# A change to a kernel

A Trainium2 kernel in raw Bass. Each change is traced through the code before it is run; then its result is given, and at the end why.

## The inputs

From the reference program:

~~~python
D_MODEL = 2048
BATCH = 1
SEQ = 256
DEPTH = 1
N_META = 16
BLOCK_Q = 128
ROPE_THETA = 500000.0
EPS = 1e-6
N_DIFF_HEADS = 8
DIFF_HEAD_DIM = 64
DIFF_V_DIM = 2 * DIFF_HEAD_DIM
DIFF_ROT_DIM = DIFF_HEAD_DIM // 4
N_FOX_HEADS = 8
FOX_HEAD_DIM = 128
N_BRANCH = 2
DIFF_QK_W = N_DIFF_HEADS * 2 * DIFF_HEAD_DIM
DIFF_V_W = N_DIFF_HEADS * DIFF_V_DIM
FOX_W = N_FOX_HEADS * FOX_HEAD_DIM
W_IN_SPLITS = (DIFF_QK_W, DIFF_QK_W, DIFF_V_W, FOX_W, FOX_W, FOX_W, N_FOX_HEADS, D_MODEL, D_MODEL)
W_IN_COLS = sum(W_IN_SPLITS)
PEER_HEADS = 8
PEER_N_KEYS = 128
PEER_N_EXPERTS = PEER_N_KEYS * PEER_N_KEYS
PEER_KEY_DIM = 128
PEER_HALF = PEER_KEY_DIM // 2
PEER_TOPK = 16
PEER_CHUNK = 128
kernel_name = 'hybrid_diff_fox_peer_meta'
_drawn_inputs = setup_inputs
def setup_inputs(seed: int = 0) -> dict:
    key = jax.random.key(seed)
    ks = jax.random.split(key, 24)
    f32 = jnp.float32
    nrm = lambda k, shape, sc: jax.random.normal(k, shape, f32) * sc
    L_ = DEPTH
    return {
        'x': nrm(ks[0], (BATCH, SEQ, D_MODEL), 1.0),
        'meta_tokens': nrm(ks[1], (N_META, D_MODEL), 1.0),
        'norm_mix_g': 1.0 + nrm(ks[2], (L_, D_MODEL), 0.02),
        'w_in': nrm(ks[3], (L_, D_MODEL, W_IN_COLS), D_MODEL ** -0.5),
        'b_forget': 2.0 + nrm(ks[4], (L_, N_FOX_HEADS), 0.5),
        'b_gate': nrm(ks[5], (L_, N_BRANCH, D_MODEL), 0.02),
        'diff_q_norm_g': 1.0 + nrm(ks[6], (L_, DIFF_HEAD_DIM), 0.02),
        'diff_k_norm_g': 1.0 + nrm(ks[7], (L_, DIFF_HEAD_DIM), 0.02),
        'fox_q_norm_g': 1.0 + nrm(ks[8], (L_, FOX_HEAD_DIM), 0.02),
        'fox_k_norm_g': 1.0 + nrm(ks[9], (L_, FOX_HEAD_DIM), 0.02),
        'lambda_q1': nrm(ks[10], (L_, DIFF_HEAD_DIM), 0.1),
        'lambda_k1': nrm(ks[11], (L_, DIFF_HEAD_DIM), 0.1),
        'lambda_q2': nrm(ks[12], (L_, DIFF_HEAD_DIM), 0.1),
        'lambda_k2': nrm(ks[13], (L_, DIFF_HEAD_DIM), 0.1),
        'diff_subln_g': 1.0 + nrm(ks[14], (L_, DIFF_V_DIM), 0.02),
        'w_branch_diff': nrm(ks[15], (L_, DIFF_V_W, D_MODEL), DIFF_V_W ** -0.5),
        'w_branch_fox': nrm(ks[16], (L_, FOX_W, D_MODEL), FOX_W ** -0.5),
        'w_out': nrm(ks[17], (L_, D_MODEL, D_MODEL), D_MODEL ** -0.5),
        'norm_peer_g': 1.0 + nrm(ks[18], (L_, D_MODEL), 0.02),
        'peer_w_query': nrm(ks[19], (L_, D_MODEL, PEER_HEADS * PEER_KEY_DIM), D_MODEL ** -0.5),
        'peer_sub_keys': nrm(ks[20], (L_, PEER_HEADS, 2, PEER_N_KEYS, PEER_HALF), PEER_HALF ** -0.5),
        'peer_expert_u': nrm(ks[21], (L_, PEER_N_EXPERTS, D_MODEL), D_MODEL ** -0.5),
        'peer_expert_v': nrm(ks[22], (L_, PEER_N_EXPERTS, D_MODEL), PEER_HEADS ** -0.5),
    }
def setup_inputs(seed=0):
    import zlib
    import numpy as np
    out = dict(_drawn_inputs(seed))
    spreads = {}
    factors = {'b_gate': 5.61,
     'diff_q_norm_g': 3.004,
     'diff_k_norm_g': 3.153,
     'fox_q_norm_g': 17.527,
     'fox_k_norm_g': 18.597,
     'lambda_q1': 6.328,
     'diff_subln_g': 9.302,
     'norm_peer_g': 11.389}
    for name, (base, spread) in spreads.items():
        noise = np.random.default_rng([zlib.crc32(name.encode()), seed]).standard_normal(out[name].shape)
        drawn = base * np.exp(spread * noise) if base else spread * noise
        out[name] = __import__('jax').numpy.asarray(drawn.astype(out[name].dtype))
    for name, factor in factors.items():
        out[name] = (out[name] * factor).astype(out[name].dtype)
    return out
~~~

## The kernel

This version passes the check below. Parts that the changes do not touch are left out, as marked.

~~~python
import numpy as np
from contextlib import ExitStack
import concourse.bass as bass
from concourse import mybir
F32 = mybir.dt.float32
F32R = mybir.dt.float32r
U32 = mybir.dt.uint32
BF16 = mybir.dt.bfloat16
ACT = mybir.ActivationFunctionType
ALU = mybir.AluOpType
AX = mybir.AxisListType
ds = bass.ds
P = 128
D = 2048
KC = D // P
META = 16
T = 256
L = META + T
HEADS = 8
PER_HEAD = 10
NK = 128
# ... lines 22 to 30 left out
HALF = 1024
# ... lines 32 to 34 left out
B_BRANCH, B_OUT, B_QUERY, B_U, B_V = KC, KC, HEADS, NK, NK
# ... lines 36 to 39 left out
F_V = F_U + B_U
BLOCKS = F_V + B_V
PIECES = [(0, 2), (2, 4), (4, 8), (8, 12), (12, 16)]
STARTS = {a: n for n, (a, b) in enumerate(PIECES)}
QK_AT = {"dq": (0, T), "dk": (T, L), "fq": (T + L, T), "fk": (2 * T + L, L)}
QK_W = 2 * (T + L)
PAIRS = (0, 2, 6, 7, 8, 9)
# ... lines 47 to 53 stand in the diff
          ("g_sub", 1), ("b_forget", 1), ("lambdas", 256), ("w_forget", KC * HEADS), ("sub_keys", HEADS * NK)]
def columns(table):
    at, out = 0, {}
    for name, w in table:
        out[name] = (at, w)
        at += w
    return out, at
def shape_constants():
    at, width = columns(CONSTS)
    c = np.zeros((P, width), np.float32)
    def put(name, v):
        a, w = at[name]
        c[:, a:a + w] = v
    rot = 16
    inv = (np.float32(500000.0) ** (-np.arange(0, rot, 2, dtype=np.float32) / np.float32(rot))).astype(np.float32)
# ... lines 69 to 81 stand in the diff
    put("mask", np.concatenate([np.where(k[:, :n] <= q + META + b * P, 0.0, NEG) for b, n in enumerate(KEYS)], 1))
    bd = np.zeros((P, P), np.float32)
    bd[:64, :64] = bd[64:, 64:] = 1.0 / 64
# ... lines 85 to 91 stand in the diff
    put("coef", np.stack([np.where(dense, NK * TD, 1), np.where(dense, TD, NK)], 2).reshape(P, 4))
    put("iota16", np.arange(TOPK)[None, :])
    put("eps", EPS)
    put("one", 1.0)
    put("rows01", [[1, 0, 0], [0, 1, -1]] + [[0, 0, 0]] * (P - 2))
    return c
def spread(ap, dim, n):
# ... lines 99 to 103 left out
        self.eng, self.sem, self.base, self.n = eng, sem, 0, 0
    def link(self, ins, before_max=False):
        self.n += 1
        ins.then_inc(self.sem, 1)
        self.eng.wait_ge(self.sem, self.base + self.n)
        if before_max:
            self.stand(self.n)
# ... lines 111 to 119 left out
def hybrid_layer(nc, stream, u_cols, u_rows, v_rows, x_t, params, consts, h1_rows, gates_at, out):
    with ExitStack() as ctx:
        def sb(name, cols, dt=F32):
            return ctx.enter_context(nc.sbuf_tensor(name, [P, cols], dt))
        def sem(name):
            return ctx.enter_context(nc.semaphore(name))
        arena = sb("arena", NK * T)
# ... lines 127 to 130 left out
        small = sb("small", 1472)
        psum = ctx.enter_context(nc.psum_tensor("psum", [P, 8 * 512], F32))
        def bank(b, a=0, w=512):
            return psum[:, b * 512 + a:b * 512 + a + w]
        class Region:
            def __init__(self, a, b):
                self.a, self.b, self.first = a, b, a
            def take(self, w):
                a = self.a
                self.a += w
                assert self.a <= self.b, (self.a, self.b)
                return arena[:, a:a + w]
            def again(self):
                return Region(self.first, self.b)
            def sub(self, w):
                a = self.a
                self.take(w)
                return Region(a, a + w)
        MID = NK * T // 2
        low, high = Region(0, MID), Region(MID, NK * T)
        c_at, c_w = columns(CONSTS)
        p_at, p_w = columns(PARAMS)
        xT = low.take(KC * L).rearrange("p (k t) -> p k t", k=KC)
        r_gates = low.sub(2 * KC * T)
        p_sb = low.take(p_w)
        scal = low.take(16)
        r_low = low.sub(MID - low.a)
        r_work = high.sub(NK * T - MID - c_w - 2 * HEADS * T)
        r_o = high.sub(2 * HEADS * T)
        c_sb = high.take(c_w)
        C = {n: c_sb[:, a:a + w] for n, (a, w) in c_at.items()}
        C.update({n: p_sb[:, a:a + w] for n, (a, w) in p_at.items()})
        wf = C["w_forget"].rearrange("p (k h) -> p k h", k=KC)
        neg_lam = scal[:, 0:1]
        gates = r_gates.again().take(2 * KC * T).rearrange("p (g t) -> p g t", g=2 * KC)
        oT = r_o.again().take(2 * HEADS * T).rearrange("p (h j t) -> p h j t", h=HEADS, j=2)
        w0 = r_work.again()
        hn = w0.take(KC * L).rearrange("p (k t) -> p k t", k=KC)
        rstd0 = w0.take(L)
        fg = [w0.take(L) for _ in range(4)]
        lam_t = w0.take(64)
        sums = [small[:, n * L:(n + 1) * L] for n in range(4)]
        wf_hi, wf_lo = (whi[:, 3 * HALF + n * P:3 * HALF + (n + 1) * P] for n in range(2))
        w1 = r_work.again()
        qk_raw = w1.take(QK_W)
        qk_sq = w1.take(QK_W)
        qk_std = w1.take(QK_W)
        qk = w1.take(QK_W)
# ... lines 179 to 191 stand in the diff
        merged = w2.take(KC * T).rearrange("p (k t) -> p k t", k=KC)
        h1T = w2.take(KC * T).rearrange("p (k t) -> p k t", k=KC)
        br = [w2.take(T) for _ in range(2)]
        h2 = merged
        rows = r_o.again().take(2 * D)
        w3 = r_gates.again()
        h2_sq = w3.take(KC * T).rearrange("p (k t) -> p k t", k=KC)
        rstd2 = w3.take(T)
        qT = w3.take(HEADS * T).rearrange("p (h t) -> p h t", h=HEADS)
        st = Region(NK * TD - 8 * TD - 4 * HEADS * NK, NK * TD - 8 * TD).take(4 * HEADS * NK).rearrange(
            "p (h b c n) -> p h b c n", h=HEADS, b=2, c=2)
        late = Region(NK * TD - 8 * TD, NK * TD)
# ... lines 204 to 211 left out
        last_chunk = Region(NK * TD - TD, NK * TD)
        picks = [last_chunk.take(2 * TOPK) if h < HEADS - 2 else small[:, 1400 + (h - 6) * 2 * TOPK:1400 + (h - 5) * 2 * TOPK]
                 for h in range(HEADS)]
        pick_at, pick_gate = [t[:, 0:TOPK] for t in picks], [t[:, TOPK:] for t in picks]
        keep = small[:, 1080:1400]
        sparse_row, sparse_gate, dense_at, dense_gate, dots = (keep[:, n * ROWS:(n + 1) * ROWS] for n in range(5))
        sparse, dense = (keep[:, 2 * n * ROWS:2 * (n + 1) * ROWS].rearrange("p (z m) -> p z m", z=2) for n in range(2))
        sc = small[:, 0:2 * NK].rearrange("p (c n) -> p c n", c=2)
        sc_left = small[:, 256:256 + 2 * NK].rearrange("p (c n) -> p c n", c=2)
        cand, cand_left = small[:, 512:768], small[:, 768:1024]
        eq = small[:, 512:1024].rearrange("p (k c m) -> p k c m", k=TOPK, c=2)
        few = small[:, 1024:1024 + TOPK + 6]
# ... lines 224 to 229 left out
        top = Region(NK * TD, NK * T)
        got = [top.take(D) for _ in range(RING)]
        acc = got[2]
        x_rows = psum[:, 4 * 512:4 * 512 + D]
        x_twice = h1T[:, 0:KC // 2, :].rearrange("p k t -> p (k t)").rearrange("p (k r t) -> p k r t", r=2, t=TS)
        slots = [raw[:, 0:D], raw[:, D:2 * D], top.take(D)]
        gate_in = [small[:, 2 * n * TD:2 * (n + 1) * TD] for n in range(2)]
        zeros = r_low.again()
        zeros.take(HEADS * L)
        zeros = zeros.take(P)
        W = arena[:, 0:NK * TD].rearrange("p (c t) -> p c t", c=NK)
# ... lines 241 to 275 left out
        def score_bank(h, c):
            return bank(2 + c, h % 2 * 2 * NK, 2 * NK)
# ... lines 278 to 292 left out
        dve_s, act_s = sem("vector_chain"), sem("scalar_chain")
        head_ms, head_std, head_normed = sem("head_mean_square"), sem("head_std"), sem("head_normed")
        rot_done, roped = sem("rope_swapped"), sem("roped")
        cum_fixed, scored, masked, exped = sem("cum_rows_fixed"), sem("scored"), sem("masked"), sem("exponentials")
        prob_ready, vt_done, v_ready = sem("probabilities"), sem("v_transposed"), sem("v_ready")
        pt_done, pt_ready, pv_done, o_ready = sem("p_transposed"), sem("p_ready"), sem("pv_done"), sem("heads_out")
        sig_done, key_scores, scores_sb = sem("sigmoids"), sem("head_key_scores"), sem("head_scores_in_sbuf")
# ... lines 300 to 305 stand in the diff
        row_in, row_used = [sem(f"expert_rows_in{n}") for n in range(RING)], sem("expert_rows_used")
        low_part = sem("x_lo_products")
        dots_act, acc_zero = sem("sparse_gelu"), sem("accumulator_zeroed")
        acc_moved, sparse_out, low_sb, res_sb, tail_moved = (
            sem("accumulator_moved"), sem("sparse_rows_summed"), sem("low_rows_in_sbuf"), sem("high_rows_in_sbuf"),
            [sem(f"low_rows_moved{n}") for n in range(2)])
        scattered = [sem(f"gates_scattered{b}") for b in range(2)]
# ... lines 313 to 319 left out
        def hi_half(act, base, k):
            s = k % 4
            act.wait_ge(landed[s], base * 4 + 16 * (k // 4 + 1))
            nc.scalar.activation(whi[:, s * HALF:(s + 1) * HALF], raw[:, s * HALF:(s + 1) * HALF],
                                 ACT.Copy).then_inc(hi_done, 1)
# ... lines 325 to 329 left out
        def hi_block(act, b):
            act.wait_ge(block_landed[b % 3], 16 * (b // 3 + (b % 3 == 2)))
            nc.scalar.activation(whi[:, b % 2 * D:(b % 2 + 1) * D], slots[b % 3], ACT.Copy).then_inc(hi_done, 2)
        def lo_block(dve, b):
            dve.wait_ge(hi_done, 2 * F_U + 2 * b + 2)
            dve.wait_ge(half_done, 2 * F_U + 2 * b - 2)
            halves = [t.rearrange("p (z n) -> p z n", z=2) for t in (slots[b % 3], f(whi[:, b % 2 * D:(b % 2 + 1) * D]))]
            nc.vector.tensor_tensor(lows[b % 2], *halves, ALU.subtract).then_inc(lo_done, 2)
        @block.sync
        def _(sp):
# ... lines 340 to 384 left out
            sp.dma_start(h1_low, h1_rows[:, 0:D]).then_inc(rows_back[0], 16)
            sp.wait_ge(lo_done, 2 * BLOCKS - 2)
            sp.dma_start(h1_high, h1_rows[:, D:2 * D]).then_inc(rows_back[1], 16)
            sp.wait_ge(row_used, 2 * ROWS)
            sp.dma_start(res[TS:P, :], acc[0:TS, :]).then_inc(acc_moved, 16)
# ... lines 390 to 401 left out
        def _(pe):
            mm = nc.tensor.matmul
            def mul_half(base, k, acc, hi, lo, start, stop, split={}):
                s = k % 4
                pe.wait_ge(hi_done, base + k + 1)
                for c in range(8):
# ... lines 408 to 410 left out
                    mm(acc, w, hi[c], start=start and c == 0, stop=False)
                    mm(acc, w, lo[c], start=False, stop=False)
                pe.wait_ge(lo_done, base + k + 1)
                s = k % 2
                for c in range(8):
                    last = mm(acc, wlo[:, s * HALF + c * P:s * HALF + (c + 1) * P], hi[c],
                              start=False, stop=stop and c == 7)
                last.then_inc(half_done, 1)
            def pair_half(base, k, b, both, hi, start, stop, split={}):
                s = k % 4
                pe.wait_ge(hi_done, base + k + 1)
                for c in range(8):
                    if c in split:
                        pe.wait_ge(split_lo, split[c])
                    mm(bank(b), whi[:, s * HALF + c * P:s * HALF + (c + 1) * P], both[c], start=start and c == 0, stop=False)
                pe.wait_ge(lo_done, base + k + 1)
                s = k % 2
                for c in range(8):
                    last = mm(bank(b, 0, T), wlo[:, s * HALF + c * P:s * HALF + (c + 1) * P], hi[c],
                              start=False, stop=stop and c == 7)
                last.then_inc(half_done, 1)
            def pair_block(base, k, b_free, b, both, hi, split=None):
                pe.wait_ge(bank_free, b_free)
                first, second = {}, {}
                if split is not None:
                    first, second = ({a - c: split + n + 1 for n, (a, _) in enumerate(PIECES) if c <= a < c + 8}
# ... lines 437 to 439 left out
            def mul_block(base, k, b_free, acc, hi, lo, split=None):
# ... lines 441 to 445 left out
                mul_half(base, k, acc, hi[0:8], lo[0:8], True, False, first)
                mul_half(base, k + 1, acc, hi[8:16], lo[8:16], False, True, second)
            pe.wait_ge(first_loaded, 16)
            for n in range(4):
                pe.wait_ge(sums_done, n + 1)
                last = mm(bank(7, 0, L), C["mean2048"], sums[n], start=n == 0, stop=n == 3)
            last.then_inc(ms_done, 1)
            pe.wait_ge(wf_rest, 1)
            for k in range(KC):
                if k in STARTS:
                    pe.wait_ge(split_lo, STARTS[k] + 1)
                for n, (w, x) in enumerate(((wf_hi, xhi), (wf_hi, xlo), (wf_lo, xhi))):
                    last = mm(psum[0:HEADS, 6 * 512:6 * 512 + L], w[:, k * HEADS:(k + 1) * HEADS], x[:, k, :],
# ... lines 459 to 462 left out
            qg = ([x_both[:, k, :, META:L] for k in range(KC)], [xhi[:, k, META:L] for k in range(KC)])
            with pe.Fori(0, HEADS) as i:
                def piece(name, a=0, w=None):
                    at, n = QK_AT[name]
                    return qk[:, at + a:at + (n if w is None else a + w)]
# ... lines 468 to 470 left out
                for p in range(PER_HEAD):
                    wide = p in (1, 3, 4, 5)
                    if wide:
                        mul_block(i * 20, 2 * p, i * PER_HEAD + p + 1, bank(p % 2, 0, L), *kv)
                    else:
                        pair_block(i * 20, 2 * p, i * PER_HEAD + p + 1, p % 2, *qg)
                    if p == 2:
                        pe.wait_ge(bank_free, i * PER_HEAD + 4)
                        pe.wait_ge(o_ready, i * 2 + 1)
# ... lines 480 to 488 stand in the diff
                    if p == 5:
                        pe.wait_ge(roped, i + 1)
                        for c, b in enumerate((3, 6)):
                            r = slice(64 * c, 64 * c + 64)
                            for n, keys in enumerate(KEYS):
                                last = mm(bank(b, n * KEYS[0], keys), piece("dq", n * P, P)[r], piece("dk", 0, keys)[r],
                                          start=True, stop=True)
                        last.then_inc(scored, 1)
                    if p == 6:
                        pe.wait_ge(head_normed, i * 2 + 2)
                        pe.wait_ge(cum_fixed, i + 1)
# ... lines 500 to 506 stand in the diff
                        pe.wait_ge(bank_free, i * PER_HEAD + p + 2)
                        nc.tensor.transpose(psum[0:META, b * 512:b * 512 + P], vT[j][:, 0:META], C["ident"])
                        for n in range(2):
                            last = nc.tensor.transpose(bank(b, P + n * P, P), vT[j][:, META + n * P:META + (n + 1) * P],
                                                       C["ident"])
                        last.then_inc(vt_done, 1)
                    if p in (7, 8):
# ... lines 514 to 516 left out
                        for n in range(2):
                            a = n * KEYS[0]
                            nc.tensor.transpose(psum[0:META, b * 512 + n * P:b * 512 + (n + 1) * P],
                                                src[:, a:a + META], C["ident"])
                            nc.tensor.transpose(bank(b, T + n * P, P), src[:, a + META:a + META + P], C["ident"])
                        if j == 0:
                            pe.wait_ge(v_ready, i * 2 + 1)
                        last = nc.tensor.transpose(bank(7, 384, P) if j == 0 else bank(6, 0, P),
                                                   src[:, KEYS[0] + META + P:SC_W], C["ident"])
                        last.then_inc(pt_done, 1)
                    if p in (8, 9):
                        j = p - 8
                        pe.wait_ge(pt_ready, i * 2 + j + 1)
                        pe.wait_ge(o_ready, i * 2 + j + 1)
# ... lines 531 to 537 stand in the diff
            hi, both = [yhi[:, k, :] for k in range(KC)], [y_both[:, k] for k in range(KC)]
            def branch_block(i, q, split):
                pe.wait_ge(bank_free, i * 2 + (F_BRANCH + q + 1))
                base = i * 4 + 2 * F_BRANCH
                pair_half(base, 2 * q, 2 + q % 2, both[0:8], hi[0:8], True, True, split[0])
                pair_half(base, 2 * q + 1, q % 2, both[8:16], hi[8:16], True, True, split[1])
            branch_block(0, 0, ({0: 6, 2: 7, 4: 8}, {0: 9, 4: 10}))
# ... lines 545 to 548 left out
            def h1_square(k, n, start, stop):
                pe.wait_ge(sq_done, n)
                return mm(bank(7, 0, T), C["mean2048"], h2_sq[:, ds(k, 1), :].rearrange("p a t -> p (a t)"),
# ... lines 552 to 560 left out
            def h1_to_rows(b, at, first, end):
                for k in range(first, end):
                    last = nc.tensor.transpose(bank(at, (k - first) * P, P), h1T[:, k, b * P:(b + 1) * P], C["ident"])
# ... lines 564 to 571 left out
            def head_scores(h):
# ... lines 573 to 575 left out
                for b in range(2):
                    for c in range(2):
                        r = slice(64 * c, 64 * c + 64)
                        last = mm(score_bank(h, c)[:, b * NK:(b + 1) * NK], qT[r, h, b * P:(b + 1) * P],
                                  C["sub_keys"][r, h * NK:(h + 1) * NK], start=True, stop=True)
                last.then_inc(key_scores, 1)
            for q in range(B_QUERY):
# ... lines 583 to 588 left out
                if q == 1:
                    for k in range(KC):
                        last = nc.tensor.transpose(bank(4, k * P, P), x_twice[:, k].rearrange("p r t -> p (r t)"), C["ident"])
# ... lines 592 to 594 left out
            def expert_block(base, b, q):
                hi_w, at = whi[:, q % 2 * D:(q % 2 + 1) * D], U_BANKS[q]
# ... lines 597 to 601 left out
                for c in range(KC):
                    mm(bank(at, 0, 2 * TD), hi_w[:, c * P:(c + 1) * P], z_all[:, :, c, 0:TD // TS, :], start=c == 0, stop=False)
                pe.wait_ge(lo_done, base * 2 + 2 * b + 2)
                for c in range(KC):
                    last = mm(bank(at, 0, TD), low(q, c), zhi[:, c, 0:TD // TS, :], start=False, stop=c == KC - 1)
# ... lines 607 to 614 left out
            def value_block(base, c, first):
                q = c % 2
                hi_w = whi[:, q * D:(q + 1) * D]
                def part(b, j, at, weights, low_part, begin, end):
                    for n in range(2):
                        src = lows[q][:, j, n * 512:(n + 1) * 512] if low_part else hi_w[:, (2 * j + n) * 512:(2 * j + n + 1) * 512]
                        last = mm(at[:, (b * 4 + j * 2 + n) * 512:(b * 4 + j * 2 + n + 1) * 512], weights, src,
# ... lines 622 to 627 left out
                part(0, 0, psum, Whi[q][:, 0:P], False, first, False)
                if first:
                    pe.wait_ge(bank_free, 2 + F_V)
                part(0, 1, psum, Whi[q][:, 0:P], False, first, False)
# ... lines 632 to 634 left out
                for j in range(2):
                    part(0, j, psum, Wlo[q][:, 0:P], False, False, False)
                    part(1, j, psum, Wboth[q], False, first, False)
                pe.wait_ge(lo_done, base * 2 + 2 * F_V + 2 * c + 2)
                for j in range(2):
                    part(1, j, psum[0:TS, :], Whi[q][:, P:TD], True, False, True)
                    part(0, j, psum, Whi[q][:, 0:P], True, False, True).then_inc(half_done, 1)
# ... lines 642 to 647 left out
        def _(act):
# ... lines 649 to 660 left out
            A(wf_hi, C["w_forget"], ACT.Copy).then_inc(wf_split, 1)
# ... lines 662 to 664 left out
            for a, b in PIECES:
                act.wait_ge(normed, b)
                A(xhi[:, a:b, :], hn[:, a:b, :], ACT.Copy).then_inc(split_hi, 1)
            hi_half(act, 0, 2)
            z8 = fg[0][0:HEADS, :]
            act.wait_ge(forget_ps, 1)
            hi_half(act, 0, 3)
            A(z8, psum[0:HEADS, 6 * 512:6 * 512 + L], ACT.Identity, bias=C["b_forget"][0:HEADS, :]).then_inc(forget_z, 1)
            act.wait_ge(lam_dots, 1)
            A(scal[:, 4:6], scal[:, 2:4], ACT.Exp).then_inc(lam_exp, 1)
# ... lines 675 to 680 stand in the diff
                    if p == 9:
                        act.wait_ge(half_done, i * 20 + 2 * p + 1)
                        hi_half(act, i * 20, 2 * p + 4)
                        A(sm[:, 18:19], C["eps"], ACT.Sqrt)
                    act.wait_ge(half_done, i * 20 + 2 * p + 2)
                    if p in (0, 2):
                        at, n = QK_AT[names[p]]
                        A(qk_raw[:, at:at + n], bank(p % 2, T, T), ACT.Copy).then_inc(low_copied, 1)
                    elif p < 4:
                        at, n = QK_AT[names[p]]
                        A(qk_raw[:, at:at + n], bank(p % 2, 0, n), ACT.Copy)
                        A(qk_sq[:, at:at + n], bank(p % 2, 0, n), ACT.Square).then_inc(bank_free, 1)
                    elif p < 6:
                        A(vT[p - 4], bank(p % 2, 0, L), ACT.Copy).then_inc(bank_free, 1)
# ... lines 695 to 707 left out
                            at, n = QK_AT[names[p]]
                            A(qk_sq[:, at:at + n], qk_raw[:, at:at + n], ACT.Square).then_inc(bank_free, 1)
                        else:
                            act.nop().then_inc(bank_free, 1)
                    if p == 3:
                        act.wait_ge(cum_moved, 32 * HEADS)
                        first, second, minus = (C["rows01"][0:2, n:n + 1] for n in range(3))
# ... lines 715 to 720 stand in the diff
                        at, n = QK_AT[q]
                        A(qk_std[:, at:at + n], bank(2, 0 if p == 2 else T, T), ACT.Sqrt, bias=eps)
                        at, n = QK_AT[k]
                        A(qk_std[:, at:at + n], bank(3 if p == 2 else 4, 0, L), ACT.Sqrt,
                          bias=eps).then_inc(head_std, 1)
                    if p in (5, 6):
                        j, b = p - 5, (7, 5)[p - 5]
                        act.wait_ge(vt_done, i * 2 + j + 1)
                        A(v[j][0:META, 0:P], psum[0:META, b * 512:b * 512 + P], ACT.Copy)
                        A(v[j][:, P:3 * P], bank(b, P, 2 * P), ACT.Copy).then_inc(v_ready, 1)
                        for c in ((0, 1), (2,))[j]:
                            act.wait_ge(masked, i * 3 + c + 1)
                            for n, keys in enumerate(KEYS):
                                s = prob[c][:, n * KEYS[0]:n * KEYS[0] + keys]
# ... lines 735 to 737 left out
                    if p in (8, 9):
# ... lines 739 to 742 left out
                        A(oT[:, ds(i, 1), j, :].rearrange("p a t -> p (a t)"), bank(2, j * T, T),
                          ACT.Copy).then_inc(o_ready, 1)
            act.wait_ge(o_ready, 2 * HEADS + 1)
            for a, b in PIECES:
                if a == HEADS:
                    act.wait_ge(heads_normed, HEADS)
                A(yhi[:, a:b, :], oT[:, a % HEADS:a % HEADS + b - a, 0 if a >= HEADS else 1, :],
                  ACT.Copy).then_inc(split_hi, 1)
# ... lines 751 to 754 left out
            def branch_low(i, m):
                q, j = m // 2, m % 2
                act.wait_ge(bank_free, i * 2 + (F_BRANCH + q + 2))
                A(br[j], bank(2 * (1 - j) + q, T, T), ACT.Copy).then_inc(low_copied, 1)
# ... lines 759 to 772 left out
            for a, b in PIECES:
# ... lines 774 to 777 left out
                A(yhi[:, a:b, :], merged[:, a:b, :], ACT.Copy).then_inc(split_hi, 1)
# ... lines 779 to 788 left out
            A(scal[:, 8:9], C["one"][:, 0:1], ACT.Sqrt)
# ... lines 790 to 792 left out
            A(rows[:, D + HALF:2 * D], bank(0, 0, HALF), ACT.Copy).then_inc(rows_act, 1)
            for a, b in PIECES:
                act.wait_ge(normed, KC + b)
                A(zhi[:, a:b], h2[:, a:b, :].rearrange("p k (g t) -> p k g t", t=TS), ACT.Copy).then_inc(split_hi, 1)
            act.wait_ge(rows_ps, 3)
            A(rows[:, 0:D], bank(2, 0, D), ACT.Copy)
            A(rows[:, D:D + HALF], bank(6, 0, HALF), ACT.Copy).then_inc(rows_act, 1)
# ... lines 800 to 802 left out
            A(x_twice, spread(h2[:, :, TD:T].unsqueeze(2), 2, 2), ACT.Copy).then_inc(x_doubled, 1)
            def head_scores(h):
# ... lines 805 to 809 left out
                for c in range(2):
                    last = A(st[:, h, :, c, :], score_bank(h, c).rearrange("p (b n) -> p b n", b=2), ACT.Copy)
                last.then_inc(scores_sb, 1)
            def route_scores(t):
                act.wait_ge(scores_sb, t // 2 + 1)
                act.wait_ge(sc_taken, t + 1)
                A(sc, st[:, t // 2, 1 - t % 2, :, :], ACT.Copy).then_inc(sc_ready, 1)
# ... lines 817 to 819 left out
            for q in range(B_QUERY):
                act.wait_ge(half_done, 2 * F_QUERY + 2 * q + 2)
                A(qT[:, q, :], bank(q % 2, T, T), ACT.Copy).then_inc(low_copied, 1)
# ... lines 823 to 844 left out
            for n in range(B_U):
# ... lines 846 to 850 left out
                A(one_weight(n), bank(U_BANKS[n % 4], TD, TD), ACT.Copy).then_inc(low_part, 1)
# ... lines 852 to 857 left out
            def weight_hi(chunk, q):
                act.wait_ge(scaled, chunk + 1)
                A(Whi[q], one_weight(chunk), ACT.Copy)
                A(Wagain[q], one_weight(chunk)[:, P:TD], ACT.Copy).then_inc(w_hi, 1)
# ... lines 862 to 870 left out
            act.wait_ge(row_used, 2 * ROWS)
            for j in range(2):
                act.wait_ge(half_done, 2 * BLOCKS - 1 + j)
                A(low_rows[TS:P, j * HALF:(j + 1) * HALF], psum[TS:P, 2048 + j * HALF:2048 + (j + 1) * HALF],
                  ACT.Copy).then_inc(low_sb, 1)
                act.wait_ge(low_sb, j + 1)
                act.dma_start(low_rows[0:TS, j * HALF:(j + 1) * HALF],
# ... lines 878 to 883 stand in the diff
                for r in range(2):
                    pool.dma_start(cum_rows[r:r + 1, h * L:(h + 1) * L], fg[2][h:h + 1, :]).then_inc(cum_moved, 16)
            pool.wait_ge(zero_set, 1)
            blank = gates_at.rearrange("p c t -> p (c t)")
            width = NK * TD // HEADS
            for h in range(HEADS):
                pool.wait_ge(o_ready, 2 * h + 1)
                pool.dma_start(blank[:, h * width:(h + 1) * width].rearrange("p (a n) -> p a n", n=P),
                               spread(zeros.unsqueeze(1), 1, width // P)).then_inc(zeroed, 16)
# ... lines 893 to 936 left out
        def _(dve):
# ... lines 938 to 951 left out
            for n, (a, b) in enumerate(PIECES):
                for k in range(a, b):
                    V.scalar_tensor_tensor(hn[:, k, :], xT[:, k, :], C["g_mix"][:, k:k + 1], rstd0, ALU.mult,
                                           ALU.mult).then_inc(normed, 1)
# ... lines 956 to 962 left out
            for n in range(2):
                a = C["lambdas"][:, n * 128:n * 128 + 64]
                b = C["lambdas"][:, n * 128 + 64:n * 128 + 128]
                last = V.tensor_tensor_reduce(out=lam_t, in0=a, in1=b, scale=1.0, scalar=0.0, op0=ALU.mult,
# ... lines 967 to 970 left out
            ch.link(V.tensor_scalar(C["g_dq"], C["g_dq"], 64 ** -0.5, None, ALU.mult))
            ch.link(V.tensor_scalar(C["g_fq"], C["g_fq"], 128 ** -0.5, None, ALU.mult))
            ch.link(V.tensor_scalar(C["g_sub"], C["g_sub"], 1.0 - LAM_INIT, None, ALU.mult))
            dve.wait_ge(loaded, 16)
            dve.wait_ge(lam_exp, 1)
            ch.link(V.tensor_tensor(scal[:, 6:7], scal[:, 4:5], scal[:, 5:6], ALU.subtract))
            ch.link(V.tensor_scalar(neg_lam, scal[:, 6:7], -1.0, -LAM_INIT, ALU.mult, ALU.add))
            z, a_, e_, l_ = (fg[n][0:HEADS, :] for n in range(4))
            dve.wait_ge(forget_z, 1)
            ch.link(V.tensor_scalar(a_, z, -1.0, None, ALU.mult))
            V.tensor_tensor(a_, a_, z, ALU.min).then_inc(forget_abs, 1)
            dve.wait_ge(forget_e, 1)
# ... lines 983 to 988 stand in the diff
                    at, n = QK_AT[name]
                    return V.scalar_tensor_tensor(qk[:, at:at + n], qk_raw[:, at:at + n], C["g_" + name],
                                                  qk_std[:, at:at + n], ALU.mult, ALU.mult)
                def mask_max(c, b):
                    for n, keys in enumerate(KEYS):
                        a = n * KEYS[0]
                        last = V.tensor_tensor_reduce(out=prob[c][:, a:a + keys], in0=bank(b, a, keys),
                                                      in1=C["mask"][:, a:a + keys], scale=-1.0, scalar=3e38,
# ... lines 997 to 999 left out
                for p in range(PER_HEAD):
                    for j in range(2):
# ... lines 1002 to 1004 left out
                        if j and p in PAIRS:
                            dve.wait_ge(low_copied, i * len(PAIRS) + (PAIRS.index(p) + 1))
                            if p < 4:
                                at = QK_AT["dq" if p == 0 else "fq"][0]
# ... lines 1009 to 1011 left out
                            V.tensor_tensor(into, bank(p % 2, 0, T), into, ALU.add).then_inc(low_added, 1)
                        if (p, j) == (3, 0):
                            dve.wait_ge(head_std, i * 2 + 1)
                            ch.link(V.reciprocal(qk_std[:, 0:T + L], qk_std[:, 0:T + L]))
                        if (p, j) == (3, 1):
                            normed_piece("dq")
                            normed_piece("dk").then_inc(head_normed, 1)
# ... lines 1019 to 1025 stand in the diff
                            dve.wait_ge(head_std, i * 2 + 2)
                            ch.link(V.reciprocal(qk_std[:, T + L:QK_W], qk_std[:, T + L:QK_W]))
                        if (p, j) == (5, 1):
                            normed_piece("fq")
                            normed_piece("fk").then_inc(head_normed, 1)
                            dve.wait_ge(scored, 1)
                            dve.wait_ge(scored, i * 2 + 1)
                            mask_max(0, 3)
# ... lines 1034 to 1039 left out
                        if (p, j) == (7, 0):
                            dve.wait_ge(exped, i * 3 + 2)
                            ch.link(V.reciprocal(zinv[:, 0:4], zsum[:, 0:4]))
                            ch.link(V.tensor_scalar(zinv[:, 2:4], zinv[:, 2:4], neg_lam, None, ALU.mult))
                            for n, keys in enumerate(KEYS):
                                s = slice(n * KEYS[0], n * KEYS[0] + keys)
                                ch.link(V.tensor_scalar(prob[1][:, s], prob[1][:, s], zinv[:, 2 + n:3 + n], None,
                                                        ALU.mult))
                                last = V.scalar_tensor_tensor(prob[0][:, s], prob[0][:, s], zinv[:, n:n + 1],
                                                              prob[1][:, s], ALU.mult, ALU.add)
                            last.then_inc(prob_ready, 1)
                            lo_half(dve, i * 20, 2 * p + j + 2)
                        if (p, j) == (7, 1):
                            dve.wait_ge(exped, i * 3 + 3)
                            ch.link(V.reciprocal(zinv[:, 4:6], zsum[:, 4:6]))
                            for n, keys in enumerate(KEYS):
                                s = slice(n * KEYS[0], n * KEYS[0] + keys)
                                last = V.tensor_scalar(prob[2][:, s], prob[2][:, s], zinv[:, 4 + n:5 + n], None, ALU.mult)
                            last.then_inc(prob_ready, 1)
                        if (p, j) == (9, 1):
# ... lines 1060 to 1062 left out
                            V.scalar_tensor_tensor(o, o, C["g_sub"], o_std, ALU.mult, ALU.mult
                                                   ).then_inc(heads_normed, 1)
                        if (p, j) in ((7, 1), (8, 1)):
# ... lines 1066 to 1068 left out
                            V.tensor_copy(pT[c][0:META, 0:T], psum[0:META, b * 512:b * 512 + T])
                            V.tensor_copy(pT[c][:, T:2 * T], bank(b, T, T))
                            V.tensor_copy(pT[c][:, 2 * T:2 * T + P],
# ... lines 1072 to 1080 left out
            def merge_product(i, q, j):
# ... lines 1082 to 1089 left out
                ch.link(V.tensor_tensor(br[j], br[j], g, ALU.mult))
# ... lines 1091 to 1114 left out
            with dve.Fori(0, B_OUT // 2) as i:
                ch.enter(i, 2)
                for q in range(2):
                    for j in range(2):
                        dve.wait_ge(half_done, i * 4 + (2 * F_OUT + 2 * q + j + 1))
                        if j:
                            at = h1T[:, ds(i * 2 + q, 1), :].rearrange("p a t -> p (a t)")
                            ch.link(V.tensor_tensor(at, bank(q, T, T),
                                                    xT[:, ds(i * 2 + q, 1), META:L].rearrange("p a t -> p (a t)"), ALU.add))
# ... lines 1124 to 1134 left out
            for n, (a, b) in enumerate(PIECES):
                for k in range(a, b):
                    V.scalar_tensor_tensor(h2[:, k, :], h1T[:, k, :], C["g_peer"][:, k:k + 1], rstd2, ALU.mult,
                                           ALU.mult).then_inc(normed, 1)
# ... lines 1139 to 1142 left out
            ch.spare = small[:, 1046:1078]
            def route(t, m):
# ... lines 1145 to 1159 left out
                if m == 3:
# ... lines 1161 to 1163 left out
                    V.tensor_tensor(idxs, idxf, spread(coef[b].unsqueeze(2), 2, TOPK), ALU.mult)
# ... lines 1165 to 1171 left out
                if m == 5:
                    ch.link(V.max(best[:, 8:16], cand_left), True)
                    V.max_index(ju[:, 8:16], best[:, 8:16], cand_left)
                    ch.link(V.tensor_scalar(neg_best, best[:, 0:1], -1.0, None, ALU.mult))
# ... lines 1176 to 1182 left out
                if m == 7:
                    ch.link(V.tensor_tensor(eq, eq, spread(idxs.unsqueeze(1), 1, TOPK), ALU.mult))
# ... lines 1185 to 1187 left out
                if m == 8:
# ... lines 1189 to 1191 left out
                    V.tensor_scalar(gate, gate_exp, gate_sum[:, 1:2], None, ALU.mult).then_inc(picked[b], 1)
            def row_product(n):
# ... lines 1194 to 1197 left out
                V.tensor_tensor_reduce(out=got[s], in0=x_rows, in1=got[s], scale=1.0, scalar=0.0, op0=ALU.mult,
                                       op1=ALU.add, accum_out=dots[:, n:n + 1]).then_inc(row_used, 1)
            def row_sum(n):
                s, k = row_buffer(n), n - ROWS
                if k == 0:
                    dve.wait_ge(row_used, ROWS)
                    V.memset(acc, 0.0).then_inc(acc_zero, 1)
                    dve.wait_ge(acc_zero, 1)
                    dve.wait_ge(dots_act, 1)
                    ch.link(V.tensor_tensor(dots, dots, sparse_gate, ALU.mult))
                dve.wait_ge(row_in[s], row_loads(n))
                dve.wait_ge(row_used, n)
                V.scalar_tensor_tensor(acc, got[s], dots[:, k:k + 1], acc, ALU.mult, ALU.add).then_inc(row_used, 1)
# ... lines 1211 to 1230 left out
            def gate_weights(chunk):
# ... lines 1232 to 1236 left out
                V.tensor_tensor(W[:, chunk, :], W[:, chunk, :], gate_in[n][:, q * TD:(q + 1) * TD], ALU.mult).then_inc(scaled, 1)
# ... lines 1238 to 1267 left out
            V.tensor_tensor(res[TS:P, :], res[TS:P, :], acc[TS:P, :], ALU.add).then_inc(sparse_out, 1)
            dve.wait_ge(sparse_out, 1)
            V.tensor_tensor(res[TS:P, :], res[TS:P, :], h1[TS:P, :], ALU.add).then_inc(sparse_out, 1)
            for j in range(2):
                dve.wait_ge(half_done, 2 * BLOCKS - 1 + j)
                half = slice(j * HALF, (j + 1) * HALF)
                V.tensor_tensor(res[0:TS, half], psum[0:TS, 2048 + j * HALF:2048 + (j + 1) * HALF], h1[0:TS, half],
# ... lines 1275 to 1279 left out
            for j in range(2):
                half = slice(j * HALF, (j + 1) * HALF)
                dve.wait_ge(tail_moved[j], 16)
                dve.wait_ge(res_sb, j + 1)
                V.tensor_tensor(res[0:TS, half], res[0:TS, half], low_rows[0:TS, half], ALU.add).then_inc(out_sb, 1)
def lay_out(inputs):
    w_in = inputs["w_in"][0]
    n = HEADS * P
# ... lines 1288 to 1293 stand in the diff
        order += [dq[:, s], dk[:, s], fq[:, s], fk[:, s], dv[:, s], fv[:, s], gate_cols[:, h * 4 * P:(h + 1) * 4 * P]]
    branch = np.concatenate([inputs["w_branch_fox"][0], inputs["w_branch_diff"][0]], 0)
    cols = np.concatenate(order + [branch, inputs["w_out"][0], inputs["peer_w_query"][0]], 1)
    first = cols.reshape(KC, P, F_U, P).transpose(2, 1, 0, 3).reshape(F_U, P, D)
    u = inputs["peer_expert_u"][0].reshape(P, NK, KC, P).transpose(1, 3, 2, 0).reshape(B_U, P, D)
    u_rows, v_rows = (np.ascontiguousarray(inputs[n][0].reshape(P, NK, D).transpose(1, 0, 2).reshape(NK * P, D))
                      for n in ("peer_expert_u", "peer_expert_v"))
    stream = np.empty((F_U + 2, 2, P, HALF), np.float32)
    for at, part in ((0, first), (F_U, u[0:2])):
        stream[at:at + len(part)] = part.reshape(len(part), P, 2, HALF).transpose(0, 2, 1, 3)
    stream = stream.reshape(2 * F_U + 4, P, HALF)
    tokens = np.concatenate([inputs["meta_tokens"], inputs["x"][0]], 0)
    x_t = np.ascontiguousarray(tokens.T.reshape(KC, P, L).transpose(1, 0, 2).reshape(P, KC * L))
    at, width = columns(PARAMS)
    params = np.zeros((P, width), np.float32)
    def put(name, v):
        a, w = at[name]
        params[0:v.shape[0], a:a + w] = v
# ... lines 1312 to 1319 stand in the diff
    put("b_forget", inputs["b_forget"][0][:, None])
    lam = np.concatenate([inputs[n][0] for n in ("lambda_q1", "lambda_k1", "lambda_q2", "lambda_k2")])
    put("lambdas", np.broadcast_to(lam, (P, 256)))
    put("w_forget", wf.reshape(KC, P, HEADS).transpose(1, 0, 2).reshape(P, KC * HEADS))
    put("sub_keys", inputs["peer_sub_keys"][0].transpose(1, 3, 0, 2).reshape(P, HEADS * NK))
    return {"stream": stream, "u_cols": u.reshape(NK * P, D), "u_rows": u_rows, "v_rows": v_rows, "x_t": x_t, "params": params, "consts": shape_constants()}
def kernel(**inputs):
    import concourse.bacc as bacc
    from concourse.bass_utils import run_bass_kernel_spmd
    inputs = {k: np.asarray(v) for k, v in inputs.items()}
    arrays = lay_out(inputs)
    nc = bacc.Bacc("TRN2", target_bir_lowering=False, num_devices=1)
    aps = {n: nc.dram_tensor(n, a.shape, F32, kind="ExternalInput").ap() for n, a in arrays.items()}
    h1_rows = nc.dram_tensor("h1_rows", (P, 2 * D), F32, kind="Internal").ap()
    gates_at = nc.dram_tensor("gates", (P, NK, TD), F32, kind="Internal").ap()
    out = nc.dram_tensor("out", (T, D), F32, kind="ExternalOutput").ap()
    hybrid_layer(nc, aps["stream"], aps["u_cols"], aps["u_rows"], aps["v_rows"], aps["x_t"], aps["params"], aps["consts"], h1_rows, gates_at, out)
    r = run_bass_kernel_spmd(nc, [arrays], core_ids=[0])
    return r.results[0]["out"].reshape(1, T, D)
~~~

## The check

Each version is built for the chip and then run in the instruction-level simulator with its race detector on. The run must end, and the outputs must be finite and agree with the reference within bounds. A version can fail by a data race, a semaphore race, a deadlock, NaN or inf, wrong values, a read of memory that it has not written, or a refusal by the build. The simulator fills memory that was never written with NaN and refuses most reads of bytes that still belong to an earlier tile.

## Change 1, to the kernel above

~~~diff
--- before.py
+++ after.py
@@ -47,7 +47,7 @@
 KEYS = (META + P, META + 2 * P)
 SC_W = sum(KEYS)
 CONSTS = [("mean2048", P), ("eps", 1), ("rope_cos", T + L), ("rope_sin", T + L), ("mask", SC_W), ("mean64", P),
-          ("mean128", P), ("swap", P), ("ident", P), ("one", 1), ("rows01", 3),
+          ("mean128", P), ("ident", P), ("one", 1), ("rows01", 3),
           ("iota16", TOPK), ("token", 2), ("coef", 4)]
 FIRST_CONSTS = P + 1
 PARAMS = [("g_mix", KC), ("g_peer", KC), ("b_gate", 2 * KC), ("g_dq", 1), ("g_dk", 1), ("g_fq", 1), ("g_fk", 1),
@@ -69,13 +69,9 @@
     ang = (np.arange(L, dtype=np.float32)[:, None] * inv[None, :]).astype(np.float32)
     cos, sin = np.cos(ang).T, np.sin(ang).T
     cc, ss = np.ones((P, L), np.float32), np.zeros((P, L), np.float32)
-    swap = np.zeros((P, P), np.float32)
     for b in (0, 64):
-        cc[b:b + 8], cc[b + 8:b + 16] = cos, cos
-        ss[b:b + 8], ss[b + 8:b + 16] = -sin, sin
-        for j in range(8):
-            swap[b + j + 8, b + j] = 1.0
-            swap[b + j, b + j + 8] = 1.0
+        cc[b:b + 8], cc[b + 32:b + 40] = cos, cos
+        ss[b:b + 8], ss[b + 32:b + 40] = -sin, sin
     put("rope_cos", np.concatenate([cc[:, META:], cc], 1))
     put("rope_sin", np.concatenate([ss[:, META:], ss], 1))
     q, k = np.arange(P)[:, None], np.arange(L)[None, :]
@@ -85,7 +81,6 @@
     put("mean64", bd)
     put("mean128", 1.0 / 128)
     put("mean2048", 1.0 / 2048)
-    put("swap", swap)
     put("ident", np.eye(P))
     dense = (np.arange(T) < TD).reshape(2, P).T
     put("token", np.where(dense, np.arange(T).reshape(2, P).T, 0))
@@ -179,13 +174,15 @@
         assert w1.a <= r_work.a + KC * L
         w1.a = w0.a
         rope_a, rope_b = w1.take(T + L), qk_sq[:, 0:T + L]
-        v = [w1.take(384) for _ in range(2)]
         cum_rows = r_low.again().take(HEADS * L)
         o_sq, o_std = small[:, T + L:2 * T + L], small[:, 2 * T + L + SC_W:3 * T + L + SC_W]
-        cum_q, cum_k = small[:, 0:T], w1.take(L)
+        padded = w1.sub(768 + T + L + 2 * 640)
+        cum_q, cum_k = padded.take(T), padded.take(L)
         vT = [w1.take(L), small[:, T:T + L]]
         prob = [w1.take(SC_W) for _ in range(2)] + [small[:, 2 * T + L:2 * T + L + SC_W]]
-        pT = [w1.take(640) for _ in range(2)]
+        v = [padded.take(384) for _ in range(2)]
+        pT = [padded.take(640) for _ in range(2)]
+        padded = padded.again().take(768 + T + L + 2 * 640)
         sm = w1.take(24)
         neg_max, zsum, zinv = sm[:, 0:6], sm[:, 6:12], sm[:, 12:18]
         w2 = r_work.again()
@@ -300,6 +297,7 @@
         rows_ps, rows_act, rows_out = sem("h1_rows_psum"), sem("h1_rows_in_sbuf"), sem("h1_rows_stored")
         sc_ready, sc_taken, best_ready, best_exp = (
             sem("head_scores_ready"), sem("head_scores_taken"), sem("head_best_ready"), sem("head_best_exp"))
+        padding_set = sem("padding_set")
         zero_set, zeroed, picked = sem("zeros_set"), sem("gates_zeroed"), [sem(f"picks_ready{b}") for b in range(2)]
         moved = [sem(f"picks_moved{n}") for n in range(2)]
         x_rows_ps, x_doubled = sem("sparse_rows_psum"), sem("sparse_tokens_doubled")
@@ -480,9 +478,6 @@
                         mm(bank(2, 0, T), C["mean64"], sq("dq"), start=True, stop=True)
                         mm(bank(3, 0, L), C["mean64"], sq("dk"), start=True, stop=True).then_inc(head_ms, 1)
                     if p == 4:
-                        pe.wait_ge(head_normed, i * 2 + 1)
-                        mm(bank(5, 512 - T, T), C["swap"], piece("dq"), start=True, stop=True)
-                        mm(bank(6, 0, L), C["swap"], piece("dk"), start=True, stop=True).then_inc(rot_done, 1)
                         pe.wait_ge(bank_free, i * PER_HEAD + 6)
                         mm(bank(2, T, T), C["mean128"], sq("fq"), start=True, stop=True)
                         mm(bank(4, 0, L), C["mean128"], sq("fk"), start=True, stop=True).then_inc(head_ms, 1)
@@ -500,7 +495,7 @@
                         for n, keys in enumerate(KEYS):
                             acc = bank(4, n * KEYS[0], keys)
                             mm(acc, piece("fq", n * P, P), piece("fk", 0, keys), start=True, stop=False)
-                            last = mm(acc, cum_q[0:2, n * P:(n + 1) * P], cum_k[0:2, 0:keys], start=False, stop=True)
+                            last = mm(acc, cum_q[:, n * P:(n + 1) * P], cum_k[:, 0:keys], start=False, stop=True)
                         last.then_inc(scored, 1)
                     if p in (5, 6):
                         j, b = p - 5, (7, 5)[p - 5]
@@ -531,7 +526,7 @@
                         pe.wait_ge(v_ready, i * 2 + j + 1)
                         if j:
                             mm(bank(7, 0, T), C["mean128"], o_sq, start=True, stop=True).then_inc(o_ms, 1)
-                        mm(bank(2, j * T, T), v[j][0:META, 0:P], pT[j][0:META, 0:T], start=True, stop=False)
+                        mm(bank(2, j * T, T), v[j][:, 0:P], pT[j][:, 0:T], start=True, stop=False)
                         mm(bank(2, j * T, T), v[j][:, P:2 * P], pT[j][:, T:2 * T], start=False, stop=False)
                         mm(bank(2, j * T + P, P), v[j][:, 2 * P:3 * P], pT[j][:, 2 * T:2 * T + P],
                            start=False, stop=True).then_inc(pv_done, 1)
@@ -675,6 +670,7 @@
             act.wait_ge(forget_abs, 1)
             ch.link(A(fg[2][0:HEADS, :], fg[1][0:HEADS, :], ACT.Exp))
             A(fg[3][0:HEADS, :], fg[2][0:HEADS, :], ACT.Ln, bias=C["one"][0:HEADS, 0:1]).then_inc(forget_e, 1)
+            act.wait_ge(padding_set, 1)
             with act.Fori(0, HEADS) as i:
                 names = ["dq", "dk", "fq", "fk"]
                 for p in range(PER_HEAD):
@@ -715,6 +711,11 @@
                         A(cum_q[0:2, :], cum_rows[0:2, ds(i * L + META, T)], ACT.Identity, scale=first, bias=second)
                         A(cum_k[0:2, :], cum_rows[0:2, ds(i * L, L)], ACT.Identity, scale=minus,
                           bias=first).then_inc(cum_fixed, 1)
+                    if p == 4:
+                        act.wait_ge(head_normed, i * 2 + 1)
+                        for a, b in ((0, 32), (32, 0), (64, 96), (96, 64)):
+                            last = A(rope_a[a:a + 32, :], qk[b:b + 32, 0:T + L], ACT.Copy)
+                        last.then_inc(rot_done, 1)
                     if p in (2, 4):
                         q, k = (("dq", "dk"), ("fq", "fk"))[p // 2 - 1]
                         act.wait_ge(head_ms, i * 2 + p // 2)
@@ -878,6 +879,7 @@
                               low_rows[TS:P, j * HALF:(j + 1) * HALF]).then_inc(tail_moved[j], 16)
         @block.gpsimd
         def _(pool):
+            nc.gpsimd.memset(padded, 0.0).then_inc(padding_set, 1)
             nc.gpsimd.memset(zeros, 0.0).then_inc(zero_set, 1)
             pool.wait_ge(cum_done, 1)
             for h in range(HEADS):
@@ -983,6 +985,7 @@
             ch.link(V.tensor_scalar(z, z, 0.0, None, ALU.min))
             ch.link(V.tensor_tensor(z, z, l_, ALU.subtract))
             V.tensor_tensor_scan(e_, C["one"][0:HEADS, :].broadcast_to([HEADS, L]), z, 0.0, ALU.mult, ALU.add).then_inc(cum_done, 1)
+            dve.wait_ge(padding_set, 1)
             with dve.Fori(0, HEADS) as i:
                 ch.enter(i, 10)
                 def normed_piece(name):
@@ -1019,7 +1022,7 @@
                         if (p, j) == (4, 1):
                             dve.wait_ge(head_normed, i * 2 + 1)
                             dve.wait_ge(rot_done, i + 1)
-                            ch.link(V.tensor_tensor(rope_a, psum[:, 6 * 512 - T:6 * 512 + L], C["rope_sin"], ALU.mult))
+                            ch.link(V.tensor_tensor(rope_a, rope_a, C["rope_sin"], ALU.mult))
                             ch.link(V.tensor_tensor(rope_b, qk[:, 0:T + L], C["rope_cos"], ALU.mult))
                             V.tensor_tensor(qk[:, 0:T + L], rope_b, rope_a, ALU.add).then_inc(roped, 1)
                         if (p, j) == (5, 0):
@@ -1288,6 +1291,9 @@
     cuts = np.cumsum([0, n, n, n, n, n, n, HEADS, D, D])
     dq, dk, dv, fq, fk, fv, wf, ga, gb = (w_in[:, a:b] for a, b in zip(cuts[:-1], cuts[1:]))
     gate_cols = np.concatenate([ga, gb], 1)
+    half = np.r_[0:8, 16:40, 8:16, 40:64]
+    turned = np.r_[half, 64 + half]
+    dq, dk = (w.reshape(D, HEADS, P)[:, :, turned].reshape(D, n) for w in (dq, dk))
     order = []
     for h in range(HEADS):
         s = slice(h * P, (h + 1) * P)
@@ -1312,8 +1318,8 @@
     put("g_mix", inputs["norm_mix_g"][0].reshape(KC, P).T)
     put("g_peer", inputs["norm_peer_g"][0].reshape(KC, P).T)
     put("b_gate", inputs["b_gate"][0].reshape(2 * KC, P).T)
-    put("g_dq", np.tile(inputs["diff_q_norm_g"][0], 2)[:, None])
-    put("g_dk", np.tile(inputs["diff_k_norm_g"][0], 2)[:, None])
+    put("g_dq", np.tile(inputs["diff_q_norm_g"][0][half], 2)[:, None])
+    put("g_dk", np.tile(inputs["diff_k_norm_g"][0][half], 2)[:, None])
     put("g_fq", inputs["fox_q_norm_g"][0][:, None])
     put("g_fk", inputs["fox_k_norm_g"][0][:, None])
     put("g_sub", inputs["diff_subln_g"][0][:, None])
~~~

### Trace

1. Hunks in order.
 - `CONSTS` loses `swap`, 128 columns. `rope_cos`/`rope_sin` rows move from b+8..b+16 to b+32..b+40.
 - Arena: `padded` (2576 columns) holds `cum_q`, `cum_k`, `v`, `pT`; `cum_q` leaves `small`.
 - New semaphore `padding_set`.
 - PE p==4: two swap matmuls (banks 5 and 6) and `pe.wait_ge(head_normed, i * 2 + 1)` go.
 - PE p==6 cum matmul, and PV at p 8/9: K grows from 2 and 16 to 128.
 - ACT: wait on `padding_set`; at p==4 four 32-partition copies qk -> rope_a, then `rot_done`.
 - Pool memset of `padded`; DVE wait on `padding_set`; DVE's sine product reads `rope_a` instead of PSUM.
 - Host: `dq`/`dk` columns and both gains permuted.

2. Space. T=256, L=272, QK_W=1056, SC_W=144+272=416. New c_w = 128+1+528+528+416+128+128+128+1+3+16+2+4 = 2011 (was 2139). r_work = 16384-2011-4096 = 10277. w0 ends at 4352+272+1088+64 = 5776. From there rope_a ends at 6304, padded at 8880, vT[0] at 9152, two prob at 9984, sm at 10008. It fits. The pieces 256+272+768+1280 = 2576 match the `sub` width, and `padded.again().take(...)` covers them exactly.

3. Does the early memset hit live data? `w1.a = w0.a` puts padded beyond hn, rstd0, fg and lam_t, so those startup buffers are disjoint. ACT and DVE both wait `padding_set` before their head loops, and their writes of cum, v and pT come inside.

4. Are the K=128 matmuls reading only written bytes? ACT writes `cum_q[0:2]`, `cum_k[0:2]`; rows 2..127 keep the zeros. `v[j][0:META, 0:P]` and `pT[c][0:META, 0:T]` are the only writes to their column ranges, so rows 16..127 stay zero in every head; v columns P:3P and pT columns T:640 get full-height data. PE needs `cum_fixed`, `v_ready`, `pt_ready`, each produced after a wait on `padding_set`. Extra terms are 0*0.

5. Permutation. `half` has 8+24+8+24 = 64 entries: old 0..7 at 0, old 8..15 at 32. Copies pair 0<->32 and 64<->96. Row r<8 gets x1*cos - x2*sin, row 32+r gets x2*cos + x1*sin; other sine rows are zero and cosine rows one. q and k share the order, so dot products hold, and mean64 is insensitive to order within 64. Gains use `[half]`. `n` is still HEADS*P=1024 at the reshape, and `order` is built afterwards. Values agree.

6. ACT copies: starts 0/32/64/96, 32 partitions, fp32 SBUF to SBUF; all 128 rows of rope_a are written. The operand is one start address per side with dim 0 stepping a row, so a different start row for output is expressible. Read-after-write: head_normed i*2+1 follows both dq and dk pieces. DVE overwrites qk only after `rot_done` i+1. For head i+1, ACT rewrites rope_a after head_normed 2(i+1)+1; DVE's queue is strict FIFO and its earlier add, which inc'd `roped`, precedes several linked operations. Closed.

7. Removed PE wait: PE now writes bank(2,T,T) on `bank_free` i*10+6 alone. Could ACT still be reading bank(2,0,T) for the dq Sqrt? Same bank would be a collision. Block p waits i*10+p+1 and needs blocks up to p-2 freed, so the offset is 2; value i*10+6 means blocks 0..3 are freed. Block 3's increment rides on ACT's Square at p==3, behind the p==2 Sqrts in ACT's strict FIFO. Head 0: 6; head 3: 36; head 7: 76. Collision closed. qk_sq for fq (p 2) and fk (p 3) is covered as well.

8. Bank 4 at p==4: last read is the previous head's `pT[1]` copy on DVE at step (8,1); PE's p==9 wait on `pt_ready` comes after it. Bank 2's upper half: `o_ready` i*2+1 at p==2. Bank 3 at p==5 waits `roped`, which follows `rot_done` and so head_normed and head_std. Banks 5 and 6 simply have one writer fewer.

9. Deadlock? ACT p==4 waits head_normed 2i+1; DVE (3,1) needs head_std 2i+1, from ACT p==2, and lo half 9, whose high half ACT converts at p==2. PE's p==4 head_ms needs no ACT p==4 step, so ACT's later Sqrt is served. DVE (4,1) gets rot_done. The DVE chain count of links is unchanged at 10. No cycle.

10. Shift of regions. Dropping 128 columns moves r_o to 26661..30757 (formerly 26533..30629). Inferred TS=64 and TD=192 (x_twice's 128-wide blocks hold two tokens groups; `keep` 320/5 gives ROWS=64). `top` starts at 24576; with RING=3, got fills to 30720 and `slots[2]` is 30720..32768. Previously r_o ended 91 columns short of slots[2]; now `rows` overlaps it by 37 columns. Is the first load of slots[2] ordered after the store of `rows` to `h1_rows`? The stores and loads stand in left-out lines.

11. What bounds this: slots[2] lay over all but the first 91 columns of c_sb before, including `ident`, so its first load has to follow the last `C["ident"]` transposes, the x_twice ones in query block 1, which come after the rows transposes and, for banks 4..7, after ACT's row copies. The ACT writes of `rows` are therefore earlier. Only the store DMA's read remains, signalled by `rows_out`; whether the load waits for that cannot be seen. The other overlaps of r_o with got existed before.

12. Late aliases of padded: br at 8192..8704 lies over pT; ACT writes br after o_ready 17, which follows the last PV reads. h1T is written later still.

13. Weighing: no printed line shows a fault. The riskiest new access printed is the PE write of bank 2 without the head_normed wait, closed by `pe.wait_ge(bank_free, i * PER_HEAD + 6)`. The residual risk is a data race between the rows store and the slots[2] load. A pass is forecast, with that reservation.

Verdict before the run: it passes the check (chance of passing: 71 in 100).

### Result

The version failed with a data race.

~~~text
RaceCondition: Single-core race (core 0)
WRITE(arena) without proper synchronization with prior op READ(arena) that updates h1_rows_stored to 16, but this WRITE only waited on h1_rows_stored >= 0. Both are SDMA packets (numbered per (queue, engine) ring, over the whole run, in the order their producers registered them): prior is packets on HWDGE queue of Activation (qActDynamicHW) engines 0,1,2,3,4,5,6,7,8,9,10,11,12,13,14,15 (#0 on engine 0); current is packets on HWDGE queue of SP (qSPDynamicHW) engines 0,1,2,3,4,5,6,7,8,9,10,11,12,13,14,15 (#251 on engine 0): different DMA queues, and nothing but a waited semaphore orders packets  [cut]
Prior Instruction I-3201 : ACT DMACopy wait:S[h1_rows_in_sbuf]>=2 out=[dt.float32@h1_rows_set:[[4096, 128], [1, 4096]]] in=[dt.float32@arena_set+26661:[[32768, 128], [1, 4096]]] queue=qActDynamicHW mode=Copy oob_is_err=True cce_op=AluOpType.bypass single_packet=False ant_dge_precooked=True  update:S[h1_rows_stored]+=16
Current Instruction I-111 :  SP DMACopy wait:S[sparse_rows_psum]>=1 out=[dt.float32@arena_set+30720:[[32768, 128], [1, 2048]]] in=[dt.float32@u_cols_set+524288:[[2048, 128], [1, 2048]]] queue=qSPDynamicHW mode=Copy oob_is_err=True cce_op=AluOpType.bypass single_packet=False ant_dge_precooked=True  update:S[block_landed2]+=16
~~~

## Trying a fix

Step 10 found the 37-column overlap of `rows` and `slots[2]`; step 11 left its ordering open. The message settles it: I-3201 reads 26661..30757, I-111 writes from 30720, waiting only on `sparse_rows_psum`. Deleting `swap` moved `r_o`; holding back its 128 columns restores the separation.

~~~diff
--- before.py
+++ after.py
@@ -151,5 +151,5 @@
         scal = low.take(16)
         r_low = low.sub(MID - low.a)
-        r_work = high.sub(NK * T - MID - c_w - 2 * HEADS * T)
+        r_work = high.sub(NK * T - MID - c_w - P - 2 * HEADS * T)
         r_o = high.sub(2 * HEADS * T)
         c_sb = high.take(c_w)
~~~

`r_work` shrinks to 10149 columns, enough for the 10008 used. `r_o` returns to 26533..30629, 91 columns short of 30720, and `c_sb` starts at 30629 as before the change, ending at 32640 with 128 columns free. The store and load then share no byte, without a new wait. The run had already passed the head loop when it stopped, so its copies and padding raised no race; wrong values or a later race remain the risk. Chance of passing: 89 in 100.

The patched version passed the check.

The pass confirms that `rows` and `slots[2]` no longer overlap and that the permuted heads and the zero padding give right values; the patched version was not run on a chip. The patch cures the fault by layout and adds no wait. It gives up the 128 columns that dropping `swap` had freed: they lie behind `c_sb`, where `slots[2]` covers them later, and `r_work` is back at 10149. The rest of the change stands.

## Why change 1 failed

The deciding rule, in the message and in the Trainium skill's DMA page, is that only a waited completion semaphore orders DMAs on different queues. A load that waits for the transposes has not thereby waited for a store. Before the change this pair needed no such wait: a 91-column gap between `rows` and `slots[2]` protected it. A chip could store expert weights in the last 37 columns of the second h1 row block; whether timing would hide it was not run.

The trace in hindsight. Step 10 found the place and its numbers hold: "now `rows` overlaps it by 37 columns". Step 11 also isolated the store's read correctly. The error is one of weight, in step 13: "no printed line shows a fault". It named the data race as a residual risk, but treated the missing order as probably present.

The printed layout spoke the other way. The earlier kernel had no overlap here and so needed no wait between the two, and no hunk of the change adds one on `rows_out`. The order carried over from `C["ident"]` covers the transposes and ACT's copies, but not an asynchronous DMA read.

Step 10's remark should have ranked first, with a data race as the forecast. Step 13 instead named the bank 2 write as the riskiest new access, which step 7 had already closed soundly. The patched version keeps that write as it was and passes.

To carry over. When a table that is allocated from one end of a hand-laid arena changes size, recompute the neighbours it shifts against buffers at fixed offsets. For each pair that newly overlaps, look for an order between the last access to the old data and the first write of the new; where the earlier access is a DMA and the new write is a DMA on a different queue, that order must come from something that proves the earlier DMA complete, such as a wait on its completion semaphore, directly or through another wait. None was needed before, so it may be missing; add it or move the two apart.
